# A change to a kernel

A Trainium2 kernel in raw Bass. Each change is traced through the code before it is run; then its result is given, and at the end why.

## The inputs

From the reference program:

~~~python
D_MODEL = 1024
BATCH = 1
SEQ = 256
DEPTH = 2
N_MIXERS = 2
N_POOL_GROUPS = 4
POOL_GROUP = D_MODEL // N_POOL_GROUPS
POOL_WINDOWS = (2, 4, 8, 16)
N_HEADS = 16
QK_NOPE = 64
QK_ROPE = 32
V_HEAD = 64
Q_LORA = D_MODEL // 4
KV_LORA = D_MODEL // 8
ROPE_THETA = 10000.0
D_FF = 11 * D_MODEL // 4
Q_BLOCK = 128
EPS = 1e-6
N_MOD = 9
N_POOL_LAYERS = (DEPTH + 1) // 2
N_MLA_LAYERS = DEPTH // 2
ATTN_SCALE = (QK_NOPE + QK_ROPE) ** -0.5
DEPTH_2 = 1
N_HEADS_A = 8
N_KV_HEADS_A = 2
HEAD_DIM_A = 64
IDX_HEADS = 8
IDX_DIM = 64
TOPK_MAX = 256
CONV_CH = 512
CONV_WIDTH = 31
N_MEM = 256
MEM_HEADS = 4
MEM_HEAD_DIM = 128
N_BRANCHES = 3
N_GROUPS = 4
EXPERTS_PER_GROUP = 8
N_EXPERTS = N_GROUPS * EXPERTS_PER_GROUP
TOP_K_INNER = 2
D_FF_EXPERT = 256
IN_COLS = sum(SPLIT_SIZES)
_drawn_inputs = setup_inputs
def setup_inputs(seed=0):
    out = dict(first_inputs(seed))
    for name, value in second_inputs(seed + 1).items():
        if name != "x":
            out[name + "_2"] = value
    return out
def setup_inputs(seed=0):
    import zlib
    import numpy as np
    out = dict(_drawn_inputs(seed))
    spreads = {}
    factors = {'pool_b': 2.883,
     'mla_q_norm': 4.269,
     'g_mix_2': 3.305,
     'b_gate_2': 8.0,
     'g_qa_2': 8.0,
     'g_ka_2': 8.0,
     'g_idx_k_2': 5.437,
     'conv_b_2': 8.0,
     'ln_g_2': 15.05,
     'ln_b_2': 37.712,
     'g_mem_2': 8.0,
     'g_qm_2': 8.0,
     'g_km_2': 8.0,
     'b_rg_2': 64.0,
     'b_re_2': 58.167,
     'g_ffn_2': 7.681}
    for name, (base, spread) in spreads.items():
        noise = np.random.default_rng([zlib.crc32(name.encode()), seed]).standard_normal(out[name].shape)
        drawn = base * np.exp(spread * noise) if base else spread * noise
        out[name] = __import__('jax').numpy.asarray(drawn.astype(out[name].dtype))
    for name, factor in factors.items():
        out[name] = (out[name] * factor).astype(out[name].dtype)
    return out
~~~

## The kernel

This version passes the check below. Parts that the changes do not touch are left out, as marked.

~~~python
from contextlib import ExitStack
import numpy as np
import concourse.bass as bass
from concourse import mybir
F32 = mybir.dt.float32
F32R = mybir.dt.float32r
I32 = mybir.dt.int32
AF = mybir.ActivationFunctionType
ALU = mybir.AluOpType
AX_X = mybir.AxisListType.X
P = 128
T = 2
S = 256
D = 1024
KD = D // P
# ... lines 16 to 20 left out
NFF = 11
# ... lines 22 to 30 left out
ADA_ORDER = [(i, j) for i in range(2) for j in range(18)]
ADA_AT, ADA_GAP = {}, {}
_left = ADA_ORDER[4:]
for _i, _s, _n, _g in ((0, 0, 11, 3), (0, 1, 6, 2), (1, 0, 2, 2)):
    for _b in range(_n):
        ADA_AT[(_i, _s, _b if _n > 6 else _b + 2)] = _left.pop(0)
    if _g == 3:
        ADA_POOL = [_left.pop(0) for _ in range(3)]
# ... lines 39 to 46 left out
    def put(self, *name):
        self.n += 1
        if name:
            self.same(*name)
        return 1
# ... lines 52 to 66 left out
class Engine:
    def __init__(self, e, sem, values, end):
        self.e, self.sem, self.values, self.end = e, sem, values, end
        self.top = {}
        self.unit_at = self.chunk_at = self.split_at = 0
        self.later, self.rate, self.after = Later(), 1.5, None
        self.holder = {}
    def wait_ge(self, sem, value):
        if value > self.top.get(sem.name, 0):
            self.e.wait_ge(sem, value)
            self.top[sem.name] = value
    def own(self):
        self.wait_ge(self.sem, self.values.n)
    def frees(self, bank, sem, values, *name):
        self.holder[bank] = (sem, values, name)
# ... lines 82 to 92 left out
    def add(self, step, name=None):
        self.steps.append([step, next(step), name])
# ... lines 95 to 110 left out
def plan(I):
# ... lines 112 to 115 left out
    def block(key, w, c0, n, K=KD):
        for k0 in range(0, K, 4):
            rows(key, w, k0, 4, c0, n)
    def wide(key, w, r0):
        v = w[r0:r0 + 256, :].rearrange("(k p) n -> p k n", p=P)
        chunks.append((key, [(v, 0)], 2, D, True))
    def ada(i, j):
        for k0 in (0, 4):
            rows(("ada", i, j), I["ada_w"][i], k0, 4, j * 512, 512, conv=False)
    def ffn(i, s):
        w = I["ffn_w_in"][i, s].rearrange("(k p) (g n) -> p k g n", p=P, g=2)
        for b in range(NFF):
            for k0 in (0, 4):
                pieces = [(w[:, k0:k0 + 4, g, b * 256:(b + 1) * 256], g * 256) for g in (0, 1)]
                chunks.append((("fi", i, s, b), pieces, 4, 512, True))
            if b:
                wide(("fo", i, s, b - 1), I["ffn_w_out"][i, s], (b - 1) * 256)
# ... lines 133 to 143 stand in the diff
    for a in ADA_GAP[0, 0]:
        ada(*a)
    ffn(0, 1)
    for a in ADA_GAP[0, 1]:
        ada(*a)
    ffn(1, 0)
    for a in ADA_GAP[1, 0]:
        ada(*a)
    block(("mi",), I["mla_w_in"][0], 0, 416)
    ada(*ADA_MLA[0])
# ... lines 154 to 158 left out
    ada(*ADA_MLA[1])
    for k in range(4):
        wide(("mo",), I["mla_w_o"][0], k * 256)
    for a in ADA_MLA[2:]:
        ada(*a)
    ffn(1, 1)
    for c0, n in PROJ:
        block(("pj",), I["w_in_2"][0], c0, n)
    for g in (0, 2, 1):
        for c in range(2):
            block(("gt",), I["w_in_2"][0], GATE0 + g * 1024 + c * 512, 512)
# ... lines 170 to 175 left out
    for _ in range(2):
        for b in range(32):
            block(("mu", b), I["w_up_2"][0, b], 0, 512)
# ... lines 179 to 182 left out
    for m, (key, pieces, kk, n, conv) in enumerate(chunks):
# ... lines 184 to 186 left out
def build(nc, I, out_ap):
    ctx = ExitStack()
    with ctx:
        def sb(name, shape, dt=F32):
            return ctx.enter_context(nc.sbuf_tensor(name, shape, dt))
        def sem(name):
            return ctx.enter_context(nc.semaphore(name))
        pe_done, act_done, dve_done = sem("pe_done"), sem("act_done"), sem("dve_done")
        tp, ta, tv = Values(), Values(), Values()
        PS = ctx.enter_context(nc.psum_tensor("banks", [P, 8, 512], F32))
        PB = [PS[:, i, :] for i in range(8)]
# ... lines 198 to 200 left out
        ident = sb("ident", [P, P])
        x = sb("x", [P, T, D])
        hh = sb("hh", [P, KD, S], F32R)
        hl = sb("hl", [P, KD, S], F32R)
        Gs = sb("Gs", [P, 3, D])
        G = [Gs[:, i, :] for i in range(3)]
# ... lines 207 to 214 left out
        ngc = sb("ngc", [P, 96])
        cc = sb("cc", [P, 48])
        sc = sb("sc", [P, KD])
        st = sb("st", [P, 280])
        flag = st[:, 276:278].bitcast(I32)
        comb = Gs[:, 0, 0:64].rearrange("p (t n) -> p t n", t=T)
        AR = sb("arena", [P, ARENA])
# ... lines 222 to 244 left out
        xn = Arena()(T, D)
        xf = xn.rearrange("p a b -> p (a b)")
        XN_END = T * D
# ... lines 248 to 250 left out
        stk0, stk1, stk2 = G[2][0:8, 256:384], G[2][0:96, 0:128], G[2][0:48, 128:256]
        SMALL = (("mla_q_norm", 2), ("mla_kv_norm", 1), ("g_mix_2", 8), ("conv_b_2", 4),
                 ("ln_g_2", 4), ("ln_b_2", 4), ("g_mem_2", 8))
        where, NSMALL = {}, 0
        for nm, n_rows in SMALL:
            where[nm] = NSMALL
            NSMALL += n_rows
        def col(nm, k):
            return cc[:, where[nm] + k:where[nm] + k + 1]
        A = Arena(XN_END)
        hp = A(KD, 272)
# ... lines 262 to 264 left out
        pbb = A(D)
        psb = A(D)
        mrow = zT.rearrange("p (a b) c -> p a (b c)", a=T)
# ... lines 268 to 319 left out
        ysb = A(D)
        xo = A(T, D)
# ... lines 322 to 325 left out
        for u, (m, h, kk, n) in enumerate(units):
# ... lines 327 to 329 left out
        for m, c in enumerate(chunks):
            fills[m % NRAW] += 16 * len(c[1])
            landed.append(fills[m % NRAW])
        def take_unit(eng, key):
            u = eng.unit_at
# ... lines 335 to 337 left out
            eng.unit_at += 1
# ... lines 339 to 346 left out
        def stream(sp, lo, hi):
            for m in range(lo, hi):
                if m >= NRAW:
                    if chunks[m - NRAW][4]:
                        sp.wait_ge(dve_done, tv("lo", unit_of[m - NRAW, 1]))
                    else:
                        sp.wait_ge(pe_done, tp("raw", m - NRAW))
                key, pieces, kk, n, conv = chunks[m]
                slot = raw[m % NRAW][:, 0:kk * n].rearrange("p (k n) -> p k n", n=n)
                for v, c0 in pieces:
                    sp.e.dma_start(slot[:, :, c0:c0 + v.shape[-1]], v).then_inc(ring[m % NRAW], 16)
# ... lines 358 to 363 left out
        def split_high(act, upto):
            while may_split(act, upto):
                u = act.split_at
                m, h, kk, n = units[u]
                w, r = kk * n, u % NUNIT
                act.wait_ge(ring[m % NRAW], landed[m])
                if u >= NUNIT:
                    act.wait_ge(pe_done, tp("used", u - NUNIT))
                act.e.activation(uh[r][:, 0:w], raw[m % NRAW][:, h * w:(h + 1) * w], AF.Copy).then_inc(
                    act_done, ta.put("hi", u))
                act.split_at += 1
        def split_low(dve, upto):
            while may_split(dve, upto):
                u = dve.split_at
                m, h, kk, n = units[u]
                w, r = kk * n, u % NUNIT
                dve.wait_ge(act_done, ta("hi", u))
                dve.e.tensor_tensor(ul[r][:, 0:w], raw[m % NRAW][:, h * w:(h + 1) * w], uh[r][:, 0:w].bitcast(F32),
                                    ALU.subtract).then_inc(dve_done, tv.put("lo", u))
                dve.split_at += 1
# ... lines 384 to 409 left out
        def linear(pe, key, K, lhi, llo, ready, banks, first=True, last=True, mid=None, tiles=T, done=None):
# ... lines 411 to 440 left out
        def loaded(name):
            if name not in L:
                L[name] = sem(f"load_{name}")
            return L[name]
        def skip_raw(eng, key):
            take_raw(eng, key)
        def idle(*weights):
            for w in weights:
                yield w
        def ada_parts_pe(pe, a, b):
            i, j = a
            r = i * 18 + j
            got = [take_raw(pe, ("ada", i, j)) for _ in range(2)]
            pe.wait_ge(loaded("ident"), 16)
            pe.wait_ge(loaded("ada_b"), 16)
            pe.take(b)
            pe.e.matmul(PB[b][0:32, :], ident[0:36, r:r + 1].to_broadcast([36, 32]), adab[0:36, :],
                        start=True, stop=False)
            pe.wait_ge(act_done, ta("sc"))
            for k in range(KD):
                m, w = got[k // 4]
                g = (k + 1) % 4
                pe.wait_ge(ring[m % NRAW], landed[m])
                mm = pe.e.matmul(PB[b][32 * g:32 * g + 32, :], sc[:, k:k + 1].to_broadcast([P, 32]), w[:, k % 4, :],
                                 start=(k < 3), stop=(k >= 4))
                if k % 4 == 3:
                    mm.then_inc(pe_done, tp.put("raw", m))
            tp.same("ada_p", a)
            pe.frees(b, act_done, ta, "ada_c", a)
        def ada_skip(eng, a):
            for _ in range(2):
                skip_raw(eng, ("ada",) + a)
        def ada_copy_act(act, a, b, buf):
            act.wait_ge(pe_done, tp("ada_p", a))
            act.own()
            act.e.activation(buf, PB[b], AF.Copy).then_inc(act_done, ta.put("ada_c", a))
        def ada_total_pe(pe, a, b, buf):
            pe.wait_ge(act_done, ta("ada_c", a))
            pe.wait_ge(loaded("sum4"), 16)
            pe.take(b)
            pe.e.matmul(PB[b], sum4[:, :], buf, start=True, stop=True).then_inc(pe_done, tp.put("ada_t", a))
            pe.frees(b, dve_done, tv, "ada_e", a)
        def ada_end_dve(dve, a, b):
            i, j = a
            s, kind, half = i * 3 + j // 6, (j // 2) % 3, j % 2
            dve.wait_ge(pe_done, tp("ada_t", a))
            if kind == 2:
                g = G[s % 3][:, half * 512:half * 512 + 512]
                dve.wait_ge(loaded(f"G{s}"), 16)
                dve.e.scalar_tensor_tensor(g, PB[b], 1.0, g, ALU.add, ALU.mult).then_inc(
                    dve_done, tv.put("ada_e", a))
                return
            d = full[:, 1, :].rearrange("p (a b) -> p a b", b=P)
            dst = ab[:, s, 1 - kind, half * 4:half * 4 + 4]
            dve.own()
            dve.e.tensor_tensor(d, PB[b].rearrange("p (a b) -> p a b", b=P),
                                ident[:, :].unsqueeze(1).to_broadcast([P, 4, P]), ALU.mult).then_inc(
                dve_done, tv.put())
            dve.own()
            dve.e.tensor_reduce(dst, d, AX_X, ALU.add).then_inc(dve_done, tv.put())
            if kind == 1:
                gc_ = ngc[:, i * 48 + (s % 3) * 16 + half * 4:i * 48 + (s % 3) * 16 + half * 4 + 4]
                dve.own()
                dve.e.scalar_tensor_tensor(dst, dst, 1.0, gc_, ALU.add, ALU.mult).then_inc(dve_done, tv.put())
            tv.same("ada_e", a)
# ... lines 506 to 533 left out
        def rstd_dve(dve, q, dst, ss, n, weight=1.0):
            c = ss.shape[-1]
            v, r, a = st[:, 128:128 + c], st[:, 160:160 + c], st[:, 192:192 + c]
            w = 1.0 / (weight * weight)
            dve.own()
            dve.e.tensor_scalar(v, ss, w / n, w * EPS, ALU.mult, ALU.add).then_inc(dve_done, tv.put("v", q))
            dve.wait_ge(act_done, ta("root", q))
            dve.e.reciprocal(r, r).then_inc(dve_done, tv.put())
            dve.own()
            dve.e.scalar_tensor_tensor(a, r, -0.5, r, ALU.mult, ALU.mult).then_inc(dve_done, tv.put())
            dve.own()
            dve.e.tensor_tensor(a, a, v, ALU.mult).then_inc(dve_done, tv.put())
            dve.own()
            dve.e.scalar_tensor_tensor(dst, a, 1.5, r, ALU.add, ALU.mult).then_inc(dve_done, tv.put("rstd", q))
        def rstd_act(act, q, c):
            act.wait_ge(dve_done, tv("v", q))
            act.e.activation(st[:, 160:160 + c], st[:, 128:128 + c], AF.Sqrt).then_inc(act_done, ta.put("root", q))
        def squares_act(act, dst, src, *name, junk=full[:, :, :].rearrange("p a b -> p (a b)")):
            act.own()
            act.e.activation(junk, src, AF.Square, accum_out=dst).then_inc(act_done, ta.put(*name))
        def diag_act(act, q, wait_x, **kw):
            for t in range(T):
                wait_x(t)
                squares_act(act, st[:, 4 + t:5 + t], x[:, t, :], "xsq", q, t, **kw)
            rstd_act(act, ("diag", q), T)
        def diag_dve(dve, q):
            dve.wait_ge(act_done, ta("xsq", q, 1))
            rstd_dve(dve, ("diag", q), st[:, 6:8], st[:, 4:6], D)
            dve.own()
            for t in range(T):
                dve.e.tensor_scalar(dgx[t], ident[:, :], st[:, 6 + t:7 + t], None, ALU.mult).then_inc(
                    dve_done, tv.put("dg", q, t))
        def turn_pe(pe, q, K, src, ready, bk=(4, 5, 6, 7), diag=False, last=("tl",), by=None):
            ready()
            pe.wait_ge(loaded("ident"), 16)
            for g in range(K // 2):
                b = bk[g % 4]
                pe.take(b)
                for k in range(2):
                    for t in range(T):
# ... lines 574 to 576 left out
                        else:
                            mm = pe.e.transpose(o, src(t, 2 * g + k), ident[:, :])
                mm.then_inc(pe_done, tp.put("T", q, g))
                sem_, values = by or (dve_done, tv)
                pe.frees(b, sem_, values, last[0], q, g)
# ... lines 582 to 590 left out
        def plain_dve(dve, q, K, dst_h, dst_l, bk=(4, 5, 6, 7)):
            for g in range(K // 2):
                dve.wait_ge(act_done, ta("th", q, g))
                dve.e.tensor_tensor(dst_l[:, 2 * g:2 * g + 2, :], bank_parts(bk[g % 4]),
                                    dst_h[:, 2 * g:2 * g + 2, :].bitcast(F32), ALU.subtract).then_inc(
                    dve_done, tv.put("tl", q, g))
        def scaled_act(act, q, K, dst):
            for g in range(K // 2):
# ... lines 599 to 601 left out
                split_high(act, act.unit_at + g + 1)
        def low_dve(dve, q, g, dst_h, dst_l):
            dve.wait_ge(act_done, ta("th", q, g))
            dve.e.tensor_tensor(dst_l[:, 2 * g:2 * g + 2, :], full_parts(g), dst_h[:, 2 * g:2 * g + 2, :].bitcast(F32),
                                ALU.subtract).then_inc(dve_done, tv.put("tl", q, g))
        def scaled_dve(dve, q, K, dst_h, dst_l, scale, bias, bk=(4, 5, 6, 7)):
            for g in range(K // 2):
# ... lines 609 to 617 left out
                split_low(dve, dve.unit_at + g + 1)
            low_dve(dve, q, K // 2 - 1, dst_h, dst_l)
        def parts_ready(pe, q):
            return lambda k: pe.wait_ge(dve_done, tv("tl", q, k // 2))
        def pre_pe(pe, s, gap=()):
# ... lines 623 to 625 left out
            gap_totals_pe(pe, gap)
            turn_pe(pe, s, KD, lambda t, k: x[:, t, k * P:(k + 1) * P], ready, diag=True, last=("tf",))
        def pre_act(act, s, gap=(), first=False):
            act.later.flush()
            if not first:
                diag_act(act, s, lambda t: act.wait_ge(dve_done, tv("x", s - 1, t)))
            gap_copies_act(act, gap)
            scaled_act(act, s, KD, hh)
        def pre_dve(dve, s, gap=(), first=False):
            dve.later.flush()
            if not first:
                diag_dve(dve, s)
            gap_totals_dve(dve, gap)
            scaled_dve(dve, s, KD, hh, hl, lambda k: ab[:, s, 0, k:k + 1], lambda k: ab[:, s, 1, k:k + 1])
        def post_act(act, s, *name):
            act.wait_ge(loaded("sum4"), 16)
            act.e.activation(st[:, 258:259], sum4[:, 0:1], AF.Sqrt).then_inc(act_done, ta.put())
            act.wait_ge(pe_done, tp(*name))
            squares_act(act, st[:, 4:5], ypsum2(0), "sq", s, 0)
            act.wait_ge(dve_done, tv("mul", s, 1))
            squares_act(act, st[:, 5:6], ypsum2(1), "sq", s, 1)
            rstd_act(act, ("post", s), T)
        def post_dve(dve, s, weight, *name):
            dve.wait_ge(pe_done, tp(*name))
            dve.own()
            dve.e.tensor_tensor(xn[:, 1, :], ypsum2(1), G[s % 3], ALU.mult).then_inc(dve_done, tv.put("mul", s, 1))
            dve.wait_ge(act_done, ta("sq", s, 0))
            dve.e.tensor_tensor(xn[:, 0, :], ypsum2(0), G[s % 3], ALU.mult).then_inc(dve_done, tv.put("mul", s, 0))
            dve.wait_ge(act_done, ta("sq", s, 1))
            update_dve(dve, s, weight)
        def update_dve(dve, s, weight):
            rstd_dve(dve, ("post", s), st[:, 6:8], st[:, 4:6], D, weight)
            dve.own()
            for t in range(T):
                dve.e.scalar_tensor_tensor(x[:, t, :], xn[:, t, :], st[:, 6 + t:7 + t], x[:, t, :], ALU.mult,
                                           ALU.add).then_inc(dve_done, tv.put("x", s, t))
        def y_frees(pe, *name):
            for t in range(T):
                for b in YB[t]:
                    pe.frees(b, dve_done, tv, *name)
        def ffn_pe(pe, q, nb, up, down, ready, between):
            def spread(b):
                pe.wait_ge(dve_done, tv("ug", q, b, 1))
                pe.take(6)
                for f in range(2):
                    for t in range(T):
                        mm = pe.e.transpose(PB[6][:, f * S + t * P:f * S + (t + 1) * P],
                                            ug[b % 2][:, t, f * P:(f + 1) * P], ident[:, :])
                mm.then_inc(pe_done, tp.put("gT", q, b))
                pe.frees(6, dve_done, tv, "gl", q, b)
            def outp(b):
                n = b % 2
                linear(pe, down(b), 2, lambda k, t: gT_h[n][:, k, t * P:(t + 1) * P],
                       lambda k, t: gT_l[n][:, k, t * P:(t + 1) * P],
                       lambda k: pe.wait_ge(dve_done, tv("gl", q, b)), YB, first=(b == 0), last=(b == nb - 1),
                       done=("out", q, b))
            for b in range(nb):
                linear(pe, up(b), KD, lh, ll, ready, [[AB[0]], [AB[1]]],
                       mid=(lambda b=b: spread(b - 1)) if b else None, done=("h", q, b))
                for t in range(T):
                    pe.frees(AB[t], dve_done, tv, "ug", q, b, t)
                if b:
                    outp(b - 1)
                between(b)
            spread(nb - 1)
            outp(nb - 1)
        def ffn_act(act, q, nb, up, down, between):
# ... lines 693 to 698 left out
            for b in range(nb):
# ... lines 700 to 703 left out
                for t in range(T):
                    act.e.activation(sg[:, t, :], PB[AB[t]][:, 0:256], AF.Silu).then_inc(
# ... lines 706 to 708 left out
                between(b)
            spread(nb - 1)
            units_act(act, down(nb - 1), 2)
        def ffn_dve(dve, q, nb, up, down, between, combine=False):
# ... lines 713 to 718 left out
            for b in range(nb):
# ... lines 720 to 731 left out
                    units_dve(dve, down(b - 1), 2)
                between(b)
            spread(nb - 1)
            units_dve(dve, down(nb - 1), 2)
        def up_key(i, s):
            return lambda b: ("fi", i, s, b)
        def down_key(i, s):
# ... lines 739 to 755 stand in the diff
                    act.wait_ge(dve_done, tv("tl", q, 3))
# ... lines 757 to 772 stand in the diff
        def gap_parts_pe(pe, pieces):
            for n, a in enumerate(pieces):
                ada_parts_pe(pe, a, 6 + n)
        def gap_skip(eng, pieces):
            for a in pieces:
                ada_skip(eng, a)
        START_BUFS = [full[:, 0, :]] + wide_bufs
        x_junk = AR[:, XN_END + 2 * D:XN_END + 3 * D]
        def start_pe(pe):
            pe.wait_ge(loaded("ident"), 16)
            pe.wait_ge(loaded("c"), 16)
            pe.e.transpose(PB[7][:, 0:8], stk0, ident[0:8, 0:8]).then_inc(pe_done, tp.put("cT"))
# ... lines 785 to 875 stand in the diff
                if g == 2:
                    for n, a in enumerate(ADA_POOL):
                        ada_total_pe(pe, a, POOL_BANKS[n], wide_bufs[n])
                for t in range(T):
                    b, c0 = YB[t][g // 2], (g % 2) * 256
                    if g % 2 == 0:
                        pe.take(b)
# ... lines 883 to 886 left out
                    for k in range(2):
                        mm = pe.e.matmul(PB[b][:, c0:c0 + 256], zT[:, 2 * g + k, t * P:(t + 1) * P], w[:, 2 * g + k, :],
                                         start=False, stop=(k == 1))
            mm.then_inc(pe_done, tp.put("raw", m))
            tp.same("pool")
            for t in range(T):
                for h in range(2):
# ... lines 894 to 899 stand in the diff
            skip_raw(act, ("pw",))
            gap_skip(act, ADA_GAP[0, 0])
            act.wait_ge(loaded("sum4"), 16)
            act.e.activation(st[:, 258:259], sum4[:, 0:1], AF.Sqrt).then_inc(act_done, ta.put())
            for t in range(T):
                act.wait_ge(dve_done, tv("yp", t, 1))
# ... lines 906 to 911 stand in the diff
                for k in range(2):
                    kk = 2 * g + k
                    dve.e.tensor_scalar(hp[:, kk, 8:264], bank_parts(g)[:, k, :], ab[:, 1, 0, kk:kk + 1],
                                        ab[:, 1, 1, kk:kk + 1], ALU.mult, ALU.add).then_inc(dve_done, tv.put())
                tv.same("tf", 1, g)
            for a in ADA_POOL:
                ada_skip(dve, a)
            skip_raw(dve, ("pw",))
            dve.wait_ge(loaded("pool"), 48)
            for g in range(4):
                src, n = hp[:, 2 * g:2 * g + 2, :], 272
# ... lines 923 to 936 left out
                dve.e.tensor_tensor(z, z, hp[:, 2 * g:2 * g + 2, 8:264], ALU.subtract).then_inc(
                    dve_done, tv.put("z", g))
                if g == 2:
                    for n, a in enumerate(ADA_POOL):
                        ada_end_dve(dve, a, POOL_BANKS[n])
# ... lines 942 to 966 left out
        class Heads:
            def __init__(self, q, nh, hd, vd, q_row, k_row, kshare, v_row, o_row, scale, pr, pT, masked=False):
# ... lines 969 to 972 left out
                self.m2 = [st[:, 96:98], st[:, 98:100]]
                self.sums, self.rs = st[:, 64:64 + 2 * nh], st[:, 224:224 + 2 * nh]
        def heads_pe(pe, A, ready):
            q, hd, vd = A.q, A.hd, A.vd
            def zero(h):
                ready()
                pe.take(6)
                for t in range(T):
                    pe.e.transpose(PB[6][0:hd, t * P:(t + 1) * P], A.q_row(h, t), ident[:, :])
                for t in range(T):
                    mm = pe.e.transpose(PB[6][0:hd, S + t * P:S + (t + 1) * P], A.k_row(h // A.kshare, t), ident[:, :])
                mm.then_inc(pe_done, tp.put("qkT", q, h))
                pe.frees(6, act_done, ta, "qk", q, h)
            def one(h):
# ... lines 987 to 993 left out
                if A.masked:
                    pe.frees(b, dve_done, tv, "sm", q, h)
                else:
                    pe.frees(b, act_done, ta, "exp", q, h)
            def two(h):
# ... lines 999 to 1001 left out
                for c in range(2):
                    for t in range(T):
                        mm = pe.e.transpose(PB[7][:, c * S + t * P:c * S + (t + 1) * P],
                                            A.pr[i][:, t * S + c * P:t * S + (c + 1) * P], ident[:, :])
                mm.then_inc(pe_done, tp.put("prT", q, h))
                pe.frees(7, act_done, ta, "pT", q, h)
# ... lines 1008 to 1028 left out
            for t in range(T):
                for hb in range((A.nh * vd + 511) // 512):
                    pe.frees(YB[t][hb], dve_done, tv, "o", q, t, hb)
# ... lines 1032 to 1099 left out
        def mla_pe(pe):
            pre_pe(pe, 4, ADA_GAP[1, 0])
            linear(pe, ("mi",), KD, lh, ll, parts_ready(pe, 4), [[AB[0]], [AB[1]]], done=("lat",))
            for t in range(T):
                pe.frees(AB[t], dve_done, tv, "lat", t)
            ada_parts_pe(pe, ADA_MLA[0], 1)
            pe.wait_ge(dve_done, tv("latn", 1))
            for k in range(3):
                b = 6 if k < 2 else 7
                pe.take(b)
                for t in range(T):
                    mm = pe.e.transpose(PB[b][:, (k % 2) * S + t * P:(k % 2) * S + (t + 1) * P],
                                        lat[:, t, k * P:(k + 1) * P], ident[:, :])
                mm.then_inc(pe_done, tp.put("latT", k))
                pe.frees(b, dve_done, tv, "cT", k)
            pe.wait_ge(dve_done, tv("cT", 2))
            for n, nm in enumerate(("mla_w_uk", "mla_w_uv")):
                m, w = take_raw(pe, (nm,))
                pe.wait_ge(ring[m % NRAW], landed[m])
                for t in range(T):
                    for c in range(2):
# ... lines 1121 to 1127 left out
                        else:
                            mm.then_inc(pe_done, tp.put("kv", n, t, c))
# ... lines 1130 to 1157 left out
        def mla_act(act):
# ... lines 1159 to 1161 left out
            for t in range(T):
                act.wait_ge(dve_done, tv("lat", t))
                for c, (a, n) in enumerate(LAT):
                    squares_act(act, st[:, 10 + 2 * c + t:11 + 2 * c + t], lat[:, t, a:a + n], "latsq", t, c,
                                junk=full[:, 1, 0:n])
# ... lines 1167 to 1169 left out
            for n, nm in enumerate(("mla_w_uk", "mla_w_uv")):
                skip_raw(act, (nm,))
                for t in range(T):
                    for c in range(2):
                        src = PB[YB[t][c]]
                        act.wait_ge(pe_done, tp("kv", n, t, c))
# ... lines 1176 to 1180 left out
                        kc.then_inc(act_done, ta.put("kv", n, t, c))
# ... lines 1182 to 1198 left out
        def mla_dve(dve):
# ... lines 1200 to 1214 left out
            for k in range(3):
                b = 6 if k < 2 else 7
                dve.wait_ge(pe_done, tp("latT", k))
                dve.e.tensor_scalar(cqT[:, k, :] if k < 2 else ckT, PB[b][:, (k % 2) * S:(k % 2) * S + S],
                                    col("mla_q_norm", k) if k < 2 else col("mla_kv_norm", 0), None,
                                    ALU.mult).then_inc(dve_done, tv.put("cT", k))
            for nm in ("mla_w_uk", "mla_w_uv"):
                skip_raw(dve, (nm,))
            dve.wait_ge(loaded("rope16"), 16)
# ... lines 1224 to 1280 left out
        def norm_dve(dve, q, ready):
# ... lines 1282 to 1293 left out
            for t in range(T):
# ... lines 1295 to 1298 left out
                for a, n, g in gains:
                    yield n * hd * 1.1e-3
                    dve.wait_ge(loaded("gains"), 16 * 5)
# ... lines 1302 to 1304 left out
        def rope_steps_dve(dve, key, a, n, ready):
            for t in range(T):
                yield n * 0.22
                dve.wait_ge(loaded("rope32"), 16)
# ... lines 1309 to 1365 left out
        def index_dve(dve):
# ... lines 1367 to 1382 left out
            dve.wait_ge(loaded("cap"), 16)
# ... lines 1384 to 1419 left out
        def taps_act(act, taps, n):
            for i, (k, j) in taps.some(n):
# ... lines 1422 to 1424 left out
                act.e.activation(dg[i % 8], ident[:, :], AF.Copy, scale=cw[:, k, j:j + 1]).then_inc(
# ... lines 1426 to 1435 left out
        def gates_pe(pe, g, c):
            j = 2 * g + c
            pe.wait_ge(loaded("b_gate"), 16)
# ... lines 1439 to 1470 left out
        def mix_pe(pe):
            turn_pe(pe, "mix", KD, lambda t, k: x[:, t, k * P:(k + 1) * P], lambda: pe.wait_ge(dve_done, tv("dg", "mix", 1)),
                    diag=True, last=("tf",))
            def conv_turn():
                pe.wait_ge(loaded("conv_w"), 16)
# ... lines 1476 to 1539 left out
        def mix_act(act):
            diag_act(act, "mix", lambda t: act.wait_ge(dve_done, tv("x", 5, t)))
# ... lines 1542 to 1613 left out
        def mix_dve(dve):
# ... lines 1615 to 1657 left out
            for t in range(T):
# ... lines 1659 to 1663 left out
                dve.e.tensor_copy(st[:, 50 + t:51 + t], s2[:, 1:2]).then_inc(dve_done, tv.put())
# ... lines 1665 to 1699 left out
        def route_pe(pe):
# ... lines 1701 to 1712 left out
            pe.wait_ge(loaded("moe"), 16 * 7)
# ... lines 1714 to 1752 left out
        def route_dve(dve):
# ... lines 1754 to 1756 left out
            dve.wait_ge(loaded("g_ffn"), 16)
# ... lines 1758 to 1763 left out
            dve.wait_ge(loaded("moe"), 16 * 7)
# ... lines 1765 to 1851 left out
        def gather_pe(pe, g, q, b=7):
# ... lines 1853 to 1859 left out
            pe.frees(b, dve_done, tv, "low", g, q)
# ... lines 1861 to 1892 left out
        def scatter_pe(pe, g, t, h, b=7):
# ... lines 1894 to 1897 left out
            pe.frees(b, dve_done, tv, "xo", g, t, h)
# ... lines 1899 to 1926 left out
        def experts_pe(pe):
            def spread(b):
# ... lines 1929 to 1931 left out
                for f in range(2):
                    mm = pe.e.transpose(PB[6][:, f * P:(f + 1) * P], upart[i][:, f * P:(f + 1) * P], ident[:, :])
                mm.then_inc(pe_done, tp.put("ueT", b))
                pe.frees(6, dve_done, tv, "uel", b)
            def outp(b):
                i, g = b % 2, b // 8
                bk = 2 * (g % 2)
                linear(pe, ("md", b), 2, lambda k, t: gT_h[i][:, k, 0:P], lambda k, t: gT_l[i][:, k, 0:P],
                       lambda k: pe.wait_ge(dve_done, tv("uel", b)), [[bk, bk + 1]], first=(b % 8 == 0),
                       last=(b % 8 == 7), tiles=1, done=("down", b))
                if b % 8 == 7:
                    for c in range(2):
                        pe.frees(bk + c, act_done, ta, "ysb", g)
# ... lines 1945 to 1947 left out
            for b in range(32):
# ... lines 1949 to 1956 left out
                pe.frees(AB[i], dve_done, tv, "ue", b)
# ... lines 1958 to 1965 left out
        def experts_act(act):
# ... lines 1967 to 1977 left out
            for b in range(32):
# ... lines 1979 to 1987 left out
                act.e.activation(sg[:, i, :], PB[AB[i]][:, 0:256], AF.Silu).then_inc(act_done, ta.put("se", b))
# ... lines 1989 to 2037 left out
        def dense_pe(pe):
            dense_start(pe)
            ffn_pe(pe, "dense", 32, mu_key, md_key, lambda k: pe.wait_ge(dve_done, tv("dense")), nothing)
        def dense_act(act):
            dense_start(act)
            act.e.activation(hh[:, :, :], hf, AF.Copy).then_inc(act_done, ta.put("dense"))
            ffn_act(act, "dense", 32, mu_key, md_key, nothing)
        def dense_dve(dve):
# ... lines 2046 to 2049 left out
            ffn_dve(dve, "dense", 32, mu_key, md_key, nothing, combine=True)
            dve.wait_ge(pe_done, tp("out", "dense", 31))
            for t in range(T):
                dve.e.tensor_tensor(x[:, t, :], x[:, t, :], ypsum2(t), ALU.add).then_inc(
                    dve_done, tv.put("x", "dense", t))
        def too_many(eng):
            eng.wait_ge(dve_done, tv("flag"))
            return eng.e.value_load(flag[0:1, 0:1], min_val=0, max_val=1) == 1
# ... lines 2058 to 2065 stand in the diff
            sub_ffn_pe(pe, 1, 0, gap=ADA_GAP[0, 1])
            gap_parts_pe(pe, ADA_GAP[1, 0])
            mla_pe(pe)
            sub_ffn_pe(pe, 1, 1, gap=ADA_MLA[2:])
            mix_pe(pe)
            route_pe(pe)
            experts_pe(pe)
            with pe.e.If(too_many(pe)):
                dense_pe(pe)
            assert pe.chunk_at == len(chunks)
# ... lines 2076 to 2086 stand in the diff
            post_act(act, 2, "out", 2, NFF - 1)
            sub_ffn_act(act, 1, 0, gap=ADA_GAP[0, 1])
            gap_skip(act, ADA_GAP[1, 0])
            post_act(act, 3, "out", 3, NFF - 1)
            mla_act(act)
            sub_ffn_act(act, 1, 1, gap=ADA_MLA[2:])
            post_act(act, 5, "out", 5, NFF - 1)
            mix_act(act)
            route_act(act)
            experts_act(act)
            with act.e.If(too_many(act)):
                dense_act(act)
# ... lines 2099 to 2106 stand in the diff
            post_dve(dve, 2, 0.5, "out", 2, NFF - 1)
            sub_ffn_dve(dve, 1, 0, gap=ADA_GAP[0, 1])
            gap_skip(dve, ADA_GAP[1, 0])
            post_dve(dve, 3, 0.5, "out", 3, NFF - 1)
            mla_dve(dve)
            sub_ffn_dve(dve, 1, 1, gap=ADA_MLA[2:])
            post_dve(dve, 5, 0.5, "out", 5, NFF - 1)
# ... lines 2114 to 2118 left out
        def gpsimd(e):
            pool = Engine(e, None, None, 0)
            def load(name, dst, src):
                pool.e.dma_start(dst, src).then_inc(loaded(name), 16)
            def gate_norm(s):
                load(f"G{s}", G[s % 3], I["norm_g"][s // 3, 2 * (s % 3) + 1:2 * (s % 3) + 2, :].to_broadcast([P, D]))
            for nm, rows in SMALL:
                load("small", stk2[where[nm]:where[nm] + rows, :], I[nm].rearrange("a (k p) -> (a k) p", p=P))
            gate_norm(0)
            gate_norm(1)
            load("pool", rc, I["rc_c"].rearrange("g n -> (g n)").unsqueeze(0).to_broadcast([P, 4 * S])
                 .rearrange("p (g n) -> p g n", n=S))
            load("pool", pbb[0:1, :], I["pool_b"].rearrange("a g n -> a (g n)"))
# ... lines 2132 to 2138 stand in the diff
            pool.wait_ge(dve_done, tv("x", 3, 1))
            load("rope16", ropeC, I["rope16_c"].rearrange("p (a t d) -> p a t d", a=2, t=2))
            pool.wait_ge(dve_done, tv("x", 5, 1))
            for i, nm in enumerate(("g_qa_2", "g_ka_2", "g_idx_k_2")):
                load("gains", gqk[:, i:i + 1, :], I[nm].unsqueeze(0).to_broadcast([P, 1, 64]))
            for i, nm in enumerate(("g_qm_2", "g_km_2")):
                load("gains", gqm[:, i, :], I[nm].to_broadcast([P, 128]))
            load("rope32", rp32, I["rope32_c"].rearrange("p (a t d) -> p a t d", a=2, t=2))
            load("cap", mask, I["cap_c"].rearrange("p (t n) -> p t n", n=S))
            load("b_gate", adab[0:6, :], I["b_gate_2"].rearrange("a (j n) -> (a j) n", n=512))
            pool.wait_ge(pe_done, tp("T", "mix", 3))
            load("conv_w", cwr, I["conv_w_2"][0].rearrange("j a n -> j (a n)"))
# ... lines 2151 to 2153 left out
            load("g_ffn", grow, I["g_ffn_2"].to_broadcast([P, D]))
            pool.wait_ge(dve_done, tv("x", 6, 1))
            load("moe", wr[:, :, 0:4], I["w_rg_2"][0].rearrange("(k p) n -> p k n", p=P))
            load("moe", wr[:, :, 4:36], I["w_re_2"][0].rearrange("(k p) n -> p k n", p=P))
            load("moe", rbias[:, 0:4], I["b_rg_2"].to_broadcast([P, 4]))
            load("moe", rbias[:, 4:36], I["b_re_2"].to_broadcast([P, 32]))
            load("moe", tie, I["tie_c"].to_broadcast([P, 8]))
            load("moe", tri, I["tri_c"].rearrange("p (a b) -> p a b", b=P))
# ... lines 2162 to 2167 stand in the diff
            sp.e.dma_start(sum4[:, :], I["sum4_c"]).then_inc(loaded("sum4"), 16)
            stream(sp, 0, main_chunks)
            for t in range(T):
                sp.wait_ge(dve_done, tv("xo", 3, t, 1))
                sp.e.dma_start(out_ap[0, t * P:(t + 1) * P, :], xo[:, t, :]).then_inc(loaded("out"), 16)
            sp.wait_ge(loaded("out"), 32)
            with sp.e.If(too_many(sp)):
                dense_start(sp)
                stream(sp, main_chunks, len(chunks))
                for t in range(T):
                    sp.wait_ge(dve_done, tv("x", "dense", t))
                    sp.e.dma_start(out_ap[0, t * P:(t + 1) * P, :], x[:, t, :]).then_inc(loaded("out"), 16)
                sp.wait_ge(loaded("out"), 64)
# ... lines 2181 to 2184 left out
        block = ctx.enter_context(nc.Block())
        block.tensor(tensor)
        block.scalar(scalar)
        block.vector(vector)
        block.gpsimd(gpsimd)
        block.sync(sync)
_INS = ["x", "c", "ada_w", "ada_b", "norm_g", "ffn_w_in", "ffn_w_out", "pool_w", "pool_b", "pool_scale",
        "mla_w_in", "mla_q_norm", "mla_kv_norm", "mla_w_uq", "mla_w_uk", "mla_w_uv", "mla_w_o", "mem_2",
        "g_mix_2", "w_in_2", "b_gate_2", "g_qa_2", "g_ka_2", "g_idx_k_2", "conv_w_2", "conv_b_2", "ln_g_2",
        "ln_b_2", "g_mem_2", "w_mem_kv_2", "g_qm_2", "g_km_2", "w_br_a_2", "w_br_b_2", "w_br_m_2", "w_o_2",
# ... lines 2195 to 2217 left out
def kernel(**inputs):
# ... lines 2219 to 2229 left out
    out = nc.dram_tensor("out_0", (1, S, D), F32, kind="ExternalOutput").ap()
# ... lines 2231 to 2233 left out
~~~

## The check

Each version is built for the chip and then run in the instruction-level simulator with its race detector on. The run must end, and the outputs must be finite and agree with the reference within bounds. A version can fail by a data race, a semaphore race, a deadlock, NaN or inf, wrong values, a read of memory that it has not written, or a refusal by the build. The simulator fills memory that was never written with NaN and refuses most reads of bytes that still belong to an earlier tile.

## Change 1, to the kernel above

~~~diff
--- before.py
+++ after.py
@@ -133,11 +133,12 @@
             if (i, s, b) in ADA_AT:
                 ada(*ADA_AT[i, s, b])
         wide(("fo", i, s, NFF - 1), I["ffn_w_out"][i, s], (NFF - 1) * 256)
-    for a in ADA_ORDER[:4]:
+    block(("kv",), I["w_mem_kv_2"][0], 0, 512)
+    ada(*ADA_ORDER[0])
+    block(("kv",), I["w_mem_kv_2"][0], 512, 512)
+    for a in ADA_ORDER[1:4]:
         ada(*a)
     ffn(0, 0)
-    for b in range(2):
-        block(("kv",), I["w_mem_kv_2"][0], b * 512, 512)
     for a in ADA_POOL:
         ada(*a)
     chunks.append((("pw",), [(I["pool_w"][0].rearrange("g (k p) n -> p (g k) n", p=P), 0)], 8, 256, False))
@@ -739,17 +740,16 @@
             return lambda b: ("fo", i, s, b)
         def nothing(b):
             return None
-        def sub_ffn_pe(pe, i, s, gap=(), between=nothing):
+        def sub_ffn_pe(pe, i, s, gap=()):
             q = i * 3 + 2 * s
             def side(b):
                 if (i, s, b) in ADA_AT:
                     ada_pe(pe, ADA_AT[i, s, b])
-                between(b)
             pre_pe(pe, q, gap)
             ffn_pe(pe, q, NFF, up_key(i, s), down_key(i, s), parts_ready(pe, q), side)
             y_frees(pe, "x", q, 0)
             pe.later.flush()
-        def sub_ffn_act(act, i, s, gap=(), between=nothing, first=False):
+        def sub_ffn_act(act, i, s, gap=(), first=False):
             q = i * 3 + 2 * s
             def side(b):
                 if (i, s, b) in ADA_AT:
@@ -757,16 +757,14 @@
                     if b and (i, s, b - 1) in ADA_AT:
                         act.wait_ge(pe_done, tp("ada_t", ADA_AT[i, s, b - 1]))
                     ada_act(act, ADA_AT[i, s, b])
-                between(b)
             pre_act(act, q, gap, first)
             ffn_act(act, q, NFF, up_key(i, s), down_key(i, s), side)
             act.later.flush()
-        def sub_ffn_dve(dve, i, s, gap=(), between=nothing, first=False):
+        def sub_ffn_dve(dve, i, s, gap=(), first=False):
             q = i * 3 + 2 * s
             def side(b):
                 if (i, s, b) in ADA_AT:
                     ada_dve(dve, ADA_AT[i, s, b])
-                between(b)
             pre_dve(dve, q, gap, first)
             ffn_dve(dve, q, NFF, up_key(i, s), down_key(i, s), side)
             dve.later.flush()
@@ -785,91 +783,79 @@
             pe.wait_ge(loaded("norm_g"), 16)
             pe.e.transpose(PB[6][:, 0:96], stk1, ident[0:96, 0:96]).then_inc(pe_done, tp.put("ngT"))
             pe.frees(6, dve_done, tv, "ngc")
-            for n, a in enumerate(ADA_ORDER[:4]):
-                ada_parts_pe(pe, a, n)
-            for n, a in enumerate(ADA_ORDER[:4]):
-                ada_total_pe(pe, a, n, START_BUFS[n])
             pe.wait_ge(loaded("small"), 16 * len(SMALL))
-            pe.e.transpose(PB[7][:, 0:NSMALL], stk2[0:NSMALL, :], ident[0:NSMALL, 0:NSMALL]).then_inc(
+            pe.e.transpose(PB[5][:, 0:NSMALL], stk2[0:NSMALL, :], ident[0:NSMALL, 0:NSMALL]).then_inc(
                 pe_done, tp.put("smallT"))
-            pe.frees(7, dve_done, tv, "cc")
-        def start_act(act):
-            act.wait_ge(pe_done, tp("cT"))
-            act.e.activation(sc[:, :], PB[7][:, 0:8], AF.Silu).then_inc(act_done, ta.put("sc"))
-            diag_act(act, 0, lambda t: act.wait_ge(loaded(f"x{t}"), 16), junk=x_junk)
-            for n, a in enumerate(ADA_ORDER[:4]):
-                ada_skip(act, a)
-                ada_copy_act(act, a, n, START_BUFS[n])
-            split_high(act, 1)
-        def start_dve(dve):
-            dve.wait_ge(pe_done, tp("ngT"))
-            dve.e.tensor_copy(ngc[:, :], PB[6][:, 0:96]).then_inc(dve_done, tv.put("ngc"))
-            dve.wait_ge(loaded("ident"), 16)
-            diag_dve(dve, 0)
-            for n, a in enumerate(ADA_ORDER[:4]):
-                ada_skip(dve, a)
-                ada_end_dve(dve, a, n)
-            split_low(dve, 1)
-            dve.wait_ge(pe_done, tp("smallT"))
-            dve.e.tensor_copy(cc[:, 0:NSMALL], PB[7][:, 0:NSMALL]).then_inc(dve_done, tv.put("cc"))
-            dve.e.memset(hp[:, :, 0:8], 0.0).then_inc(dve_done, tv.put())
-            dve.e.memset(hp[:, :, 264:272], 0.0).then_inc(dve_done, tv.put())
-        def mem_norm_act(act):
-            yield 0.5
-            act.wait_ge(loaded("mem"), 16)
-            squares_act(act, st[:, 8:9], mrow[:, 0, :], junk=hp[:, 0:4, 8:264])
-            yield 0.5
-            squares_act(act, st[:, 9:10], mrow[:, 1, :], "memsq", junk=hp[:, 0:4, 8:264])
-            yield 1.0
-            rstd_act(act, "mem", T)
-            yield 0.7
-            yield 0.7
-        def mem_norm_dve(dve):
-            yield 0.5
-            yield 0.5
-            yield 1.0
-            dve.wait_ge(act_done, ta("memsq"))
-            rstd_dve(dve, "mem", st[:, 10:12], st[:, 8:10], D)
-            for t in range(T):
-                yield 0.7
-                dve.own()
-                dve.e.tensor_scalar(mrow[:, t, :], mrow[:, t, :], st[:, 10 + t:11 + t], None, ALU.mult).then_inc(
-                    dve_done, tv.put("mem", t))
-        MEM_STEPS = (0.5, 0.5, 1.0, 0.7, 0.7)
-        def kv_pe(pe):
+            pe.frees(5, dve_done, tv, "cc")
+            pe.frees(7, act_done, ta, "sc")
             turn_pe(pe, "mem", KD, lambda t, k: mrow[:, t, k * P:(k + 1) * P],
                     lambda: pe.wait_ge(dve_done, tv("mem", 1)), last=("tf",))
             ready = parts_ready(pe, "mem")
             linear(pe, ("kv",), KD, lh, ll, ready, [[4], [5]], done=("k",))
+            ada_parts_pe(pe, ADA_ORDER[0], 0)
             linear(pe, ("kv",), KD, lh, ll, ready, [[6], [7]], done=("v",))
             for t in range(T):
                 pe.frees(4 + t, act_done, ta, "k", t)
                 pe.frees(6 + t, act_done, ta, "v", t)
-        def kv_act(act):
+            for n in (1, 2, 3):
+                ada_parts_pe(pe, ADA_ORDER[n], n)
+            for n, a in enumerate(ADA_ORDER[:4]):
+                ada_total_pe(pe, a, n, START_BUFS[n])
+        def start_act(act):
+            act.wait_ge(pe_done, tp("cT"))
+            act.e.activation(sc[:, :], PB[7][:, 0:8], AF.Silu).then_inc(act_done, ta.put("sc"))
+            act.wait_ge(loaded("mem"), 16)
+            for t in range(T):
+                act.e.dma_start(x[:, t, :], I["x"][0, t * P:(t + 1) * P, :]).then_inc(loaded(f"x{t}"), 16)
+            for t in range(T):
+                squares_act(act, st[:, 8 + t:9 + t], mrow[:, t, :], "memsq", t, junk=hp[:, 0:4, 8:264])
+            rstd_act(act, "mem", T)
             scaled_act(act, "mem", KD, hh)
-            act.wait_ge(dve_done, tv("tl", "mem", 3))
-            post_act(act, 0, "out", 0, NFF - 1)
-            diag_act(act, 1, lambda t: act.wait_ge(dve_done, tv("x", 0, t)))
             units_act(act, ("kv",), KD)
             act.wait_ge(pe_done, tp("k"))
             for t in range(T):
                 act.e.activation(KM[:, t, :], PB[4 + t], AF.Copy).then_inc(act_done, ta.put("k", t))
+            ada_skip(act, ADA_ORDER[0])
+            ada_copy_act(act, ADA_ORDER[0], 0, START_BUFS[0])
             units_act(act, ("kv",), KD)
+            diag_act(act, 0, lambda t: act.wait_ge(loaded(f"x{t}"), 16), junk=x_junk)
             act.wait_ge(pe_done, tp("v"))
             for t in range(T):
                 act.e.activation(VM[:, t, :], PB[6 + t], AF.Copy).then_inc(act_done, ta.put("v", t))
-        def kv_dve(dve):
+            for n in (1, 2, 3):
+                ada_skip(act, ADA_ORDER[n])
+                ada_copy_act(act, ADA_ORDER[n], n, START_BUFS[n])
+            split_high(act, act.unit_at + 1)
+        def start_dve(dve):
+            dve.wait_ge(pe_done, tp("ngT"))
+            dve.e.tensor_copy(ngc[:, :], PB[6][:, 0:96]).then_inc(dve_done, tv.put("ngc"))
+            dve.wait_ge(pe_done, tp("smallT"))
+            dve.e.tensor_copy(cc[:, 0:NSMALL], PB[5][:, 0:NSMALL]).then_inc(dve_done, tv.put("cc"))
+            dve.wait_ge(act_done, ta("memsq", 1))
+            rstd_dve(dve, "mem", st[:, 10:12], st[:, 8:10], D)
+            dve.own()
+            for t in range(T):
+                dve.e.tensor_scalar(mrow[:, t, :], mrow[:, t, :], st[:, 10 + t:11 + t], None, ALU.mult).then_inc(
+                    dve_done, tv.put("mem", t))
             scaled_dve(dve, "mem", KD, hh, hl, lambda k: col("g_mem_2", k), lambda k: 0.0)
-            post_dve(dve, 0, 0.5, "out", 0, NFF - 1)
-            diag_dve(dve, 1)
             units_dve(dve, ("kv",), KD)
+            ada_skip(dve, ADA_ORDER[0])
             units_dve(dve, ("kv",), KD)
+            dve.e.memset(hp[:, :, 0:8], 0.0).then_inc(dve_done, tv.put())
+            dve.e.memset(hp[:, :, 264:272], 0.0).then_inc(dve_done, tv.put())
+            dve.wait_ge(loaded("ident"), 16)
+            diag_dve(dve, 0)
+            for a in ADA_ORDER[1:4]:
+                ada_skip(dve, a)
+            for n, a in enumerate(ADA_ORDER[:4]):
+                ada_end_dve(dve, a, n)
+            split_low(dve, dve.unit_at + 1)
         POOL_BANKS = (4, 5, 7)
         def pool_pe(pe):
+            for n, a in enumerate(ADA_POOL):
+                ada_parts_pe(pe, a, POOL_BANKS[n])
             turn_pe(pe, 1, KD, lambda t, k: x[:, t, k * P:(k + 1) * P], lambda: pe.wait_ge(dve_done, tv("dg", 1, 1)),
                     bk=(0, 1, 2, 3), diag=True, last=("tf",))
-            for n, a in enumerate(ADA_POOL):
-                ada_parts_pe(pe, a, POOL_BANKS[n])
             m, w = take_raw(pe, ("pw",))
             pe.wait_ge(loaded("pool"), 48)
             for g in range(4):
@@ -894,6 +880,8 @@
                     pe.frees(YB[t][h], dve_done, tv, "yp", t, h)
             gap_parts_pe(pe, ADA_GAP[0, 0])
         def pool_act(act):
+            post_act(act, 0, "out", 0, NFF - 1)
+            diag_act(act, 1, lambda t: act.wait_ge(dve_done, tv("x", 0, t)))
             for n, a in enumerate(ADA_POOL):
                 ada_skip(act, a)
                 ada_copy_act(act, a, POOL_BANKS[n], wide_bufs[n])
@@ -906,6 +894,8 @@
                 squares_act(act, st[:, 4 + t:5 + t], xn[:, t, :], "sq", 1, t)
             rstd_act(act, ("post", 1), T)
         def pool_dve(dve):
+            post_dve(dve, 0, 0.5, "out", 0, NFF - 1)
+            diag_dve(dve, 1)
             for g in range(4):
                 dve.wait_ge(pe_done, tp("T", 1, g))
                 dve.own()
@@ -2058,8 +2048,7 @@
         def tensor(e):
             pe = Engine(e, pe_done, tp, main_units)
             start_pe(pe)
-            sub_ffn_pe(pe, 0, 0, between=lambda b: pe.later.add(idle(*MEM_STEPS)) if b == 5 else None)
-            kv_pe(pe)
+            sub_ffn_pe(pe, 0, 0)
             pool_pe(pe)
             sub_ffn_pe(pe, 0, 1, gap=ADA_GAP[0, 0])
             gap_parts_pe(pe, ADA_GAP[0, 1])
@@ -2076,11 +2065,8 @@
         def scalar(e):
             act = Engine(e, act_done, ta, main_units)
             act.e.dma_start(stk1, I["norm_g"].rearrange("i m (k p) -> (i m k) p", p=P)).then_inc(loaded("norm_g"), 16)
-            for t in range(T):
-                act.e.dma_start(x[:, t, :], I["x"][0, t * P:(t + 1) * P, :]).then_inc(loaded(f"x{t}"), 16)
             start_act(act)
-            sub_ffn_act(act, 0, 0, between=lambda b: act.later.add(mem_norm_act(act)) if b == 5 else None, first=True)
-            kv_act(act)
+            sub_ffn_act(act, 0, 0, first=True)
             pool_act(act)
             sub_ffn_act(act, 0, 1, gap=ADA_GAP[0, 0])
             gap_skip(act, ADA_GAP[0, 1])
@@ -2099,8 +2085,7 @@
         def vector(e):
             dve = Engine(e, dve_done, tv, main_units)
             start_dve(dve)
-            sub_ffn_dve(dve, 0, 0, between=lambda b: dve.later.add(mem_norm_dve(dve)) if b == 5 else None, first=True)
-            kv_dve(dve)
+            sub_ffn_dve(dve, 0, 0, first=True)
             pool_dve(dve)
             sub_ffn_dve(dve, 0, 1, gap=ADA_GAP[0, 0])
             gap_skip(dve, ADA_GAP[0, 1])
@@ -2132,7 +2117,6 @@
             load("pool", psb, I["pool_scale"].to_broadcast([P, D]))
             pool.wait_ge(dve_done, tv("cc"))
             gate_norm(2)
-            load("mem", mrow, I["mem_2"][0].rearrange("(t p) n -> p t n", p=P))
             for s in (3, 4, 5):
                 pool.wait_ge(dve_done, tv("x", s - 3, 1))
                 gate_norm(s)
@@ -2162,6 +2146,7 @@
             load("moe", iota, I["iota_c"].to_broadcast([P, P]))
         def sync(e):
             sp = Engine(e, None, None, 0)
+            sp.e.dma_start(mrow, I["mem_2"][0].rearrange("(t p) n -> p t n", p=P)).then_inc(loaded("mem"), 16)
             sp.e.dma_start(stk0, I["c"].rearrange("a (k p) -> (a k) p", p=P)).then_inc(loaded("c"), 16)
             sp.e.dma_start(ident[:, :], I["ident_c"]).then_inc(loaded("ident"), 16)
             sp.e.dma_start(adab[0:36, :], I["ada_b"].rearrange("i (j n) -> (i j) n", n=512)).then_inc(loaded("ada_b"), 16)
~~~

### Trace

1. The diff in order.
 - `plan`: the chunk order becomes kv 0:512, ada 0, kv 512:1024, ada 1 to 3, then `ffn(0, 0)`.
 - `sub_ffn_*`: the `between` argument goes.
 - `start_pe`: small transpose to bank 5; frees for 5 and 7; the mem turn and both kv linears (banks 4 to 7) enter; ada 0 sits between the linears, ada 1 to 3 and the totals follow.
 - `start_act`: x loads after the mem wait; mem squares, KM and VM copies, ada copies; `diag_act(act, 0)` after the second kv units.
 - `start_dve`: mem norm, kv units, the two `hp` memsets, then `diag_dve(dve, 0)`, then ada ends.
 - `pool_*`: ada parts precede the turn; post and diag calls move in.
 - Queues: the mrow load moves from gpsimd to the head of sync; x loads leave the head of scalar.

2. Do chunk order and takers agree? PE takes kv, kv (k0 = 0, 4), ada 0 twice, kv, kv, then ada 1, 2, 3. ACT runs kv units, skips ada 0, runs kv units, skips 1 to 3. DVE runs the same sequence. This equals the new `plan`, so no key mismatch arises.

3. Are start banks 4 to 7 safe? cT writes bank 7, ngT bank 6, smallT bank 5. The holders are `ngc` for 6, `cc` for 5 and `sc` for 7. `turn_pe` calls `pe.take(b)` for 4, 5, 6, 7. The DVE copies of 6 and 5 come before any mem norm, and ACT's Silu read of 7 is first in `start_act`. Every holder is produced without needing the turn, so neither a collision nor a cycle follows.

4. Is `mrow` complete before use? Sync sends it with `.then_inc(loaded("mem"), 16)`; ACT waits 16 before its squares; DVE waits `ta("memsq", 1)` before scaling; PE waits `tv("mem", 1)`. The DMA page of the Trainium skill says the full 16 means that all data landed. This chain closes. The old wait on `cc` protected `stk2` in G[2], and `gate_norm(2)` still follows it.

5. Can START_BUFS[0], `full[:, 0, :]`, be overwritten while the mem turn still uses it? ACT copies ada 0 after `tp("ada_p", a)`. PE issues that ada after the K linear, which waits for `tv("tl", "mem", 3)`, DVE's last read of `full_parts`. The copy is therefore ordered behind the reads.

6. May `hh` and `hl` be refilled for sublayer 0? ACT waits `tp("v")`, the end of the second kv linear, before leaving `start_act`. DVE's ada ends wait for PE totals issued after that linear. Both refills come behind the last mem reads.

7. Next, the moved `hp` memsets. The layout: `A = Arena(XN_END)` and first `hp = A(KD, 272)`, so `hp` takes words XN_END + 0 to XN_END + 2176. Row k starts at 272k; row 7 starts at 1904. `hp[:, 7, 0:8]` is 1904 to 1912, and `hp[:, 7, 264:272]` is 2168 to 2176. `x_junk = AR[:, XN_END + 2 * D:XN_END + 3 * D]` is 2048 to 3072. So row 7's right pad lies inside `x_junk`; rows 0 to 6 (row 6 ends at 1904) do not.

8. Who writes these words, and in what order? ACT, after the second `units_act`, runs `diag_act(act, 0, ..., junk=x_junk)`: for t = 0 and t = 1 `squares_act` issues `activation(junk, src, AF.Square, accum_out=dst)`, each filling the 1024 words. Its waits are `loaded(f"x{t}")` at 16 and `act.own()`, ACT's own counter. DVE, after the second `units_dve`, issues `dve.e.memset(hp[:, :, 264:272], 0.0)` with no wait, and only then `diag_dve(dve, 0)`, which waits `ta("xsq", q, 1)`.

9. Does some earlier wait order them? For ACT before DVE: the DVE waits ahead of the memset are the mem norm, the `th` steps, and `ta("hi", u)` for units that ACT splits before its squares. None names `xsq`. For DVE before ACT: `units_act` needs raw chunks and `tp("used", ...)`, which follow from DVE lows of kv units, all earlier than the memset. The ACT waits on `tp("v")` and `tp("ada_p")` come after the squares, and even those do not depend on the memset. Bodies of `units_*` are left out, but their position puts both before these two instructions. The first wait after which DVE is behind the squares is inside `diag_dve`, after the memset.

10. What did the old order have? `diag_dve(dve, 0)` came first, so its `xsq` 1 wait stood ahead of both memsets. That wait is on the wrong side now. The overview page of the Trainium skill says engines run in parallel and are ordered only by semaphores, so two writes to words 2168 to 2176 on all 128 partitions are unordered. If ACT lands last, the pads hold squares of x rather than zeros, and the pool windows would read them: a later, value-level consequence of the same fault.

11. Could `x_junk` damage mrow as well? If it reaches into zT, ACT writes it only after `scaled_act(act, "mem", ...)`, which follows the PE transposes of mrow; those reads are over. The mem junk `hp[:, 0:4, 8:264]` misses every pad and is written before the x squares on ACT.

12. Does the pool reordering hang? PE's ada parts on 4, 5, 7 need `ug` and other frees given in the FFN; the turn on banks 0 to 3 takes after `("x", 0, 0)`, and `post_dve` now opens `pool_dve`. ACT's copies come after post and diag, which need only DVE's x update. No cycle appears. The block-5 `later` steps (`idle`, `mem_norm_act`, `mem_norm_dve`) go on all three engines together.

13. Weighing: banks, chunk order, mrow, `full` and `hh` close through named waits. The right-pad memset against the ACT junk write does not close in either direction on any schedule, since no semaphore path joins them. A race detector should report it before any output comparison, so the forecast is a data race in SBUF; wrong values would be secondary.

Verdict before the run: it fails with a data race (chance of passing: 4 in 100).

### Result

The version failed with a data race.

~~~text
RaceCondition: Single-core race (core 0)
WRITE(arena) without proper synchronization with prior op WRITE(arena) which is DVE instruction #31, but this WRITE is only synchronized with DVE instructions through #26.
Prior Instruction I-13473 : DVE Memset out=[dt.float32@arena_set+2312:[[11460, 128], [272, 8], [1, 8]]] mode=Const constant=0  update:S[dve_done]++1
Current Instruction I-10400 : ACT Activation wait:S[act_done]>=19 out=[dt.float32@arena_set+4096:[[11460, 128], [1, 1024]], dt.float32@st_set+4:[[280, 128], [1, 1]]] in=[dt.float32@x_set:[[2048, 128], [1, 1024]], 0, 1, 0] func=ActivationFunctionType.Square  update:S[act_done]++1
~~~

## Trying a fix

Steps 7 to 10 found this fault. DVE #31, at arena+2312, is the memset of `hp[:, :, 264:272]`; the ACT Square at arena+4096 writes `x_junk`, knowing DVE only through #26. Row 7's right pad overlaps it, and the `xsq` wait of `diag_dve(dve, 0)` must precede the memset.

~~~diff
--- before.py
+++ after.py
@@ -842,8 +842,8 @@
             ada_skip(dve, ADA_ORDER[0])
             units_dve(dve, ("kv",), KD)
+            dve.wait_ge(loaded("ident"), 16)
+            diag_dve(dve, 0)
             dve.e.memset(hp[:, :, 0:8], 0.0).then_inc(dve_done, tv.put())
             dve.e.memset(hp[:, :, 264:272], 0.0).then_inc(dve_done, tv.put())
-            dve.wait_ge(loaded("ident"), 16)
-            diag_dve(dve, 0)
             for a in ADA_ORDER[1:4]:
                 ada_skip(dve, a)
~~~

`diag_dve(dve, 0)` waits for `ta("xsq", 0, 1)`, so both ACT writes of `x_junk` are complete before either memset, and the zeros land last. ACT's squares need no memset, so no cycle arises. DVE counts follow the names on both passes. The remaining risk is a second fault in the moved memory path or the pool reordering, hidden because the run stopped early; the traced waits there close, so passing is likely. Chance of passing: 86 in 100.

The patched version failed with a data race.

~~~text
RaceCondition: Single-core race (core 0)
WRITE(full) without proper synchronization with prior op READ(full) which is DVE instruction #179, but this WRITE is only synchronized with DVE instructions through #177.
Prior Instruction I-13780 : DVE TensorReduce wait:S[dve_done]>=178 out=[dt.float32@ab_set+32:[[96, 128], [1, 4]]] in=[dt.float32@full_set+512:[[1024, 128], [128, 4], [1, 128]]] op=AluOpType.add axis=AxisListType.X  update:S[dve_done]++1
Current Instruction I-10669 : ACT Activation wait:S[act_done]>=142 out=[dt.float32@full_set:[[1024, 128], [1, 1024]], dt.float32@st_set+4:[[280, 128], [1, 1]]] in=[dt.float32@banks_set:[[4096, 128], [1, 1024]], 0, 1, 0] func=ActivationFunctionType.Square  update:S[act_done]++1
~~~

### A second try, on top of the first

The first fault is gone; another that it hid now shows. DVE #179 is the `tensor_reduce` of `ada_end_dve` reading `full[:, 1, :]`. Its output `ab_set+32` is s 2, kind 1, half 0, so the piece is (0, 14), entry 14 of `ADA_ORDER`, which `ADA_AT` gives to block 10 of `ffn(0, 0)`. ACT's Square of the banks is the first one in `post_act(act, 0, ...)`; its default junk is all 1024 words of `full`. It waits for PE's `out` and ACT's own count, and knows DVE only through #177. Before the change, `kv_act` waited for `tv("tl", "mem", 3)`, issued after `sub_ffn_dve` had issued that piece; moving `post_act` to the head of `pool_act` dropped this order. The repair must supply `ada_e` of block 10 there. Other printed sublayers place their last piece at block 7 or 3, followed by more `ug` waits.

~~~diff
--- before.py
+++ after.py
@@ -881,4 +881,5 @@
             gap_parts_pe(pe, ADA_GAP[0, 0])
         def pool_act(act):
+            act.wait_ge(dve_done, tv("ada_e", ADA_AT[0, 0, NFF - 1]))
             post_act(act, 0, "out", 0, NFF - 1)
             diag_act(act, 1, lambda t: act.wait_ge(dve_done, tv("x", 0, t)))
~~~

`tv.same("ada_e", a)` names the count after the last instruction of `ada_end_dve`, so the read of `full` is over before the Square. DVE needs only PE's total and ACT's copy of that piece, and both engines issue these before `pool_act` or `pool_pe`; `post_dve` comes later on DVE, so no cycle arises. A further lost order in the pool section could still be hidden, but `diag_act`'s squares wait on `x`, `pool_act`'s own on `yp`, and PE's bank writes on their frees. Chance of passing: 85 in 100.

The patched version passed the check.

The runs confirm that each edit removed its reported race, the second tested on top of the first; the patched version was not run on a chip. It cures both faults. The memsets no longer overlap the x squares, and `post_act`'s Sqrt now waits too; a wait just ahead of its first Square would serve as well. The first try's "the traced waits there close" is false: the move into `pool_act` had lost one. The second try's claim that block 10's piece is issued before the pool section rests on the left-out bodies of `Later` and the `ada_*` helpers; the passing run agrees with it.

## Why change 1 failed

The overview page of the Trainium skill makes unsynchronized access to one memory by two engines a real hazard. Before the change, `diag_dve` stood ahead of the memsets, and the wait on `tl` stood ahead of `post_act`. A write to shared scratch must be ordered behind another engine's earlier reads and writes of those words, by its own wait or by another that implies it; a wait for its own input may not give that. A chip could keep squares of x in a pad that the pool windows should read as zero; not run.

The trace in hindsight. The forecast was right, by the real cause of the first race. Steps 7 to 10 decided it.

Step 9 is false in "The ACT waits on `tp("v")` and `tp("ada_p")` come after the squares": the `ada_p` wait for `ADA_ORDER[0]` comes before them; it does not depend on the memset. Its list of the DVE waits ahead of the memset also leaves out `tp("ngT")` and `tp("smallT")`, which do not depend on the squares either. Step 12 is false in "which need only DVE's x update": `post_act` also waits for `sum4`, PE's `out` and DVE's `mul`.

Step 12 tested only for a hang and missed the dropped `tl` wait; the second run confirmed the race that this left, and the patched version passed with a wait in its place. Step 13 is wrong to count `full` among what closes: step 5 followed only `full[:, 0, :]` during the start, not the squares of `post_act`. Steps 3, 5 and 12 rested partly on left-out bodies of `take`, `linear` and the bank lists.

To carry over. When startup work is reordered across engines, compute the word ranges of scratch outputs against neighbouring buffers, and check that each initializing memset still follows the wait that ordered it, or another that gives the same order. List the waits lost with each removed block, since one may also guard shared scratch.
